# A change to a kernel

A Trainium2 kernel in raw Bass. Each change is traced through the code before it is run; then its result is given, and at the end why.

## The inputs

From the reference program:

~~~python
D_MODEL = 1024
BATCH = 1
SEQ = 256
DEPTH = 2
N_MIXERS = 2
SB_HEADS = 16
SB_HEAD_DIM = D_MODEL // SB_HEADS
Q_BLOCK = 128
RET_HEADS = 8
RET_QK_DIM = D_MODEL // RET_HEADS
RET_V_DIM = 2 * RET_QK_DIM
RET_CHUNK = 128
ROPE_BASE = 10000.0
N_EXPERTS = 16
N_GROUPS = 4
EXPERTS_PER_GROUP = N_EXPERTS // N_GROUPS
TOP_K = 2
D_EXPERT = D_MODEL // 2
N_SB = (DEPTH + 1) // 2
N_RET = DEPTH // 2
DEEPNORM_ALPHA = (2 * DEPTH) ** 0.25
DEEPNORM_BETA = (8 * DEPTH) ** -0.25
LN_EPS = 1e-5
DEPTH_2 = 1
SSM_WIDTH = D_MODEL // 2
SSM_GROUP = 16
SSM_GROUPS = SSM_WIDTH // SSM_GROUP
SSM_STATE = 64
DT_MIN = 1e-3
DT_MAX = 1e-1
ATTN_HEADS = 8
ATTN_KV_HEADS = 2
HEAD_DIM = 64
ATTN_WIDTH = ATTN_HEADS * HEAD_DIM
IDX_HEADS = 8
IDX_DIM = 32
TOPK_MAX = 256
ROPE_THETA = 10000.0
NEG_BIG = -1e30
PEER_HEADS = 8
PEER_KEYS = 128
PEER_EXPERTS = PEER_KEYS * PEER_KEYS
PEER_KEY_DIM = 128
PEER_TOPK = 16
PEER_CHUNK = 128
NORM_EPS = 1e-6
IN_WIDTH = sum(IN_SPLITS)
_drawn_inputs = setup_inputs
def setup_inputs(seed=0):
    out = dict(first_inputs(seed))
    for name, value in second_inputs(seed + 1).items():
        if name != "x":
            out[name + "_2"] = value
    return out
def setup_inputs(seed=0):
    import zlib
    import numpy as np
    out = dict(_drawn_inputs(seed))
    spreads = {}
    factors = {'ret_gn_g': 2.8,
     'a_re_2': 200.0,
     'norm_f_g_2': 22.945,
     'a_im_2': 30.376,
     'log_dt_2': 30.824,
     'b_re_2': 37.92,
     'b_im_2': 37.152,
     'c_re_2': 35.232,
     'c_im_2': 38.168}
    for name, (base, spread) in spreads.items():
        noise = np.random.default_rng([zlib.crc32(name.encode()), seed]).standard_normal(out[name].shape)
        drawn = base * np.exp(spread * noise) if base else spread * noise
        out[name] = __import__('jax').numpy.asarray(drawn.astype(out[name].dtype))
    for name, factor in factors.items():
        out[name] = (out[name] * factor).astype(out[name].dtype)
    return out
~~~

## The kernel

This version passes the check below. Parts that the changes do not touch are left out, as marked.

~~~python
from contextlib import ExitStack
import concourse.bass as bass
import numpy as np
from concourse import mybir
from concourse.alu_op_type import AluOpType as ALU
F32 = mybir.dt.float32
BF16 = mybir.dt.bfloat16
I32 = mybir.dt.int32
F32R = mybir.dt.float32r
U32 = mybir.dt.uint32
ACT = mybir.ActivationFunctionType
AX = mybir.AxisListType
P = 128
T = 256
TT = T // P
D = 1024
KD = D // P
CHUNK = 4096
COLS = CHUNK // KD
RING = 3
# ... lines 21 to 29 left out
GROUPS = 4
# ... lines 31 to 53 left out
class Core:
    def __init__(self, nc, ctx, inputs):
# ... lines 56 to 59 left out
        self.bank = ctx.enter_context(nc.psum_tensor("bank", [P, 8, 512], F32))
# ... lines 61 to 67 left out
        self.iota = self.consts[:, 6, :]
        self.x = self.sb("x", [P, TT, D])
        self.landed = [nc.alloc_semaphore(f"landed{s}") for s in range(RING)]
        self.chunk_used = nc.alloc_semaphore("chunk_used")
# ... lines 72 to 75 left out
    def sb(self, name, shape, dt=F32):
        return self.ctx.enter_context(self.nc.sbuf_tensor(name, shape, dt))
# ... lines 78 to 84 left out
class Chain:
    def __init__(self, eng, sem):
        self.eng, self.sem, self.n = eng, sem, 0
    def step(self, ins):
        self.n += 1
        ins.then_inc(self.sem, 1)
        return ins
    def settle(self):
        self.eng.wait_ge(self.sem, self.n)
    def do(self, ins):
        self.step(ins)
        self.settle()
# ... lines 97 to 103 left out
    K.fetched = max(K.fetched, upto)
def wait_chunk(pe, K, n):
    pe.wait_ge(K.landed[n % RING], 16 * (n // RING + 1))
def feature_product(pe, K, n, xT, bank0, slot=None, land=None):
# ... lines 108 to 116 left out
def token_product(pe, K, n, xT, banks, cols=COLS, kt=KD, start=True, stop=True):
    wait_chunk(pe, K, n)
    w = K.ring[:, n % RING, 0:kt * cols].rearrange("p (k c) -> p k c", k=kt)
    for tt in range(TT):
# ... lines 121 to 123 left out
    last.then_inc(K.chunk_used, 1)
class SplitProducts:
    Q = 4
    def __init__(self, K, scope, name, n0, x=None, x_done=False):
        split = lambda n, shape: scope.enter_context(K.nc.sbuf_tensor(f"{name}_{n}", [P] + shape, F32R))
        self.K, self.n0 = K, n0
        self.w_hi, self.w_lo = split("w_hi", [self.Q, KD * P]), split("w_lo", [self.Q, KD * P])
# ... lines 131 to 143 left out
    def low_x(self, dve):
        dve.wait_ge(self.x_high, 1)
        dve.tensor_tensor(self.x_lo[:], self.K.hT[:], self.x_hi[:].bitcast(F32), ALU.subtract).then_inc(self.x_low, 1)
# ... lines 147 to 157 left out
    def low(self, pool, n, by_columns):
        for q in range(self.Q):
            pool.wait_ge(self.hi_made, self.Q * (n - self.n0) + q + 1)
            pool.tensor_tensor(self.shaped(self.w_lo, q, by_columns), self.quarter(n, q, by_columns),
                               self.shaped(self.w_hi, q, by_columns).bitcast(F32), ALU.subtract).then_inc(self.lo_made, 1)
    def feature_product(self, pe, n, bank0):
        if not self.x_done:
            pe.wait_ge(self.x_low, 1)
        for q in range(self.Q):
            pe.wait_ge(self.lo_made, self.Q * (n - self.n0) + q + 1)
            out = self.K.bank[:, bank0 + q // 2, (q % 2) * T:(q % 2 + 1) * T]
            high, low = (self.shaped(w, q, True) for w in (self.w_hi, self.w_lo))
# ... lines 170 to 175 left out
        pe.sem_inc(self.K.chunk_used, 1)
    def token_quarter(self, pe, n, q, banks, x=None, part=0, start=True, stop=True):
        x_hi, x_lo = x or (self.x_hi, self.x_lo)
        pe.wait_ge(self.lo_made, self.Q * (n - self.n0) + q + 1)
        high, low = (self.shaped(w, q, False) for w in (self.w_hi, self.w_lo))
        for tt in range(TT):
# ... lines 182 to 187 left out
    def feature_step(self, pe, n, k, banks):
        if k == 0:
            pe.wait_ge(self.lo_made, self.Q * (n - self.n0 + 1))
        for q in range(self.Q):
            out = self.K.bank[:, banks[q], 0:T]
            high, low = (self.shaped(w, q, True)[:, k, :] for w in (self.w_hi, self.w_lo))
# ... lines 194 to 198 left out
    def retire(self, pe, n):
        pe.wait_ge(self.used, self.Q * (n - self.n0 + 1))
        pe.sem_inc(self.K.chunk_used, 1)
# ... lines 202 to 207 left out
    K.hT = sb("hT", [P, KD, T])
    K.mod = sb("mod", [P, 3 * D])
    K.ring = sb("ring", [P, RING, CHUNK])
    K.c_row = sb("c_row", [P, D])
    K.mods, K.mod_bias = sb("mods", [P, 4, MODS]), sb("mod_bias", [P, 4, MODS])
    K.ln_cols, K.cols = sb("ln_cols", [P, 2, 4, KD]), sb("cols", [P, 2, KD])
    K.router, K.router_b = sb("router", [P, KD, EXPERTS]), sb("router_b", [P, EXPERTS])
def split_buffers(K, scope):
    K.halves = scope.enter_context(K.nc.sbuf_tensor("halves", [P, 2, KD * T], F32R))
    K.x_hi, K.x_lo = (K.halves[:, i, :].rearrange("p (k t) -> p k t", k=KD) for i in range(2))
class Modulations:
    def __init__(self, K, scope, name, blocks, slots):
        self.K, self.blocks, self.slots = K, blocks, slots
        self.ring = scope.enter_context(K.nc.sbuf_tensor(f"{name}_mod_ring", [P, slots, D], F32))
# ... lines 222 to 224 left out
    def fetch(self, sp, first, last):
        for b in range(first, last):
# ... lines 227 to 229 left out
            sp.dma_start(self.ring[:, b % self.slots, :], self.K.A["ada_t"][row, p]).then_inc(self.landed[b % self.slots], 16)
# ... lines 231 to 245 left out
class GateRow:
    def __init__(self, K, name, row, banks):
        self.K, self.row, self.banks = K, row, banks
        self.column, self.diagonal, self.made, self.taken = (
            K.sem(f"{name}_gate_{s}") for s in ("column", "diagonal", "made", "taken"))
# ... lines 251 to 259 left out
    def tensor(self, pe):
        pe.wait_ge(self.diagonal, KD)
        for i in range(2):
            pe.matmul(self.K.bank[:, self.banks + i, :], self.K.ones_neg, self.diag[:, 4 * i:4 * i + 4, :], start=True,
                      stop=True).then_inc(self.made, 1)
    def scalar_take(self, act):
        for i in range(2):
            act.wait_ge(self.made, i + 1)
            act.activation(self.K.mod[:, 2 * D + i * 512:2 * D + (i + 1) * 512], self.K.bank[:, self.banks + i, :], ACT.Copy,
                           scale=-1.0).then_inc(self.taken, 1)
def occupy(pe, K, bank, times):
    for _ in range(times):
        pe.matmul(K.bank[:, bank, :], K.ident, K.consts[:, 0:4, :], start=True, stop=True)
def turn_tokens(pe, K, h, h_ready, turned):
    for tt in range(TT):
# ... lines 275 to 291 left out
    def __init__(self, K, scope, name, s, split=False, last=False, by_half=False):
        self.K, self.s, self.split, self.last, self.by_half = K, s, split, last, by_half
# ... lines 294 to 299 left out
    def tensor_turn(self, pe, tt, occupied=0):
        occupy(pe, self.K, 6, occupied)
        for half in range(2):
# ... lines 303 to 311 left out
        K, mine = self.K, slice(tt * P, (tt + 1) * P)
# ... lines 313 to 327 left out
        K, c, s, cols = self.K, self.c, self.s, slice(half * 512, (half + 1) * 512)
# ... lines 329 to 336 left out
        K, c, s = self.K, self.c, self.s
        dve.wait_ge(self.std_ready, tt + 1)
        c.do(dve.reciprocal(self.std[:, tt:tt + 1], self.std[:, tt:tt + 1]))
        for half in range(2):
# ... lines 341 to 344 left out
        K, c, mine = self.K, self.c, slice(tt * P, (tt + 1) * P)
# ... lines 346 to 355 left out
def affine_rows(sp, K, norm, g_row, b_row, rows_in):
    sp.dma_start(g_row, K.A["ln_g"][norm:norm + 1, :].to_broadcast([P, D])).then_inc(rows_in, 16)
    sp.dma_start(b_row, K.A["ln_b"][norm:norm + 1, :].to_broadcast([P, D])).then_inc(rows_in, 16)
def stick_breaking_stage(K):
    nc = K.nc
    n0 = START["sb_in"]
    W = T + P
    act_done, dve_done, q_zeroed, zeroed = (K.sem(f"sb_{s}") for s in ("act_done", "dve_done", "q_zeroed", "v_zeroed"))
    with ExitStack() as stage:
# ... lines 365 to 376 left out
        with ExitStack() as scope, nc.Block() as block:
            products = SplitProducts(K, scope, "sb_in", n0, (K.x_hi, K.x_lo), True)
            c_in, small_in, c_wide, turned, cols_ready, h_raw, h_made, x_high, x_low, bias_ready, chain = (
# ... lines 380 to 382 left out
            def _(sp):
                sp.dma_start(K.c_row[:], K.A["c_row"].to_broadcast([P, D])).then_inc(c_in, 16)
# ... lines 385 to 393 left out
            def _(pool):
# ... lines 395 to 397 left out
                for k in range(KD):
                    pool.wait_ge(x_high, k + 1)
                    pool.tensor_tensor(K.x_lo[:, k, :], K.hT[:, k, :], K.x_hi[:, k, :].bitcast(F32), ALU.subtract).then_inc(x_low, 1)
# ... lines 401 to 425 left out
            def empty(eng, i, done):
                def scaled(out, src, scale):
# ... lines 428 to 431 left out
                for j in range(6):
# ... lines 433 to 441 left out
                    eng.wait_ge(K.chunk_used, n0 + j + 1)
                    if 2 <= j < 4:
                        c = 4 * (j - 2) + 2 * i
                        scaled(kT[:, c:c + 2, :], src.rearrange("p (c t) -> p c t", c=2), 1.0).then_inc(done, 1)
# ... lines 446 to 458 left out
            def _(act):
# ... lines 460 to 463 left out
                act.dma_start(K.router_b[:], K.A["router_b"].to_broadcast([P, EXPERTS])).then_inc(K.small_loaded, 16)
# ... lines 465 to 473 left out
                for k in range(KD):
# ... lines 475 to 480 left out
                    act.activation(K.hT[:, k, :], K.hT[:, k, :], ACT.Identity,
                                   bias=K.mods[:, 0, 2 * k:2 * k + 1], scale=K.mods[:, 0, 2 * k + 1:2 * k + 2]).then_inc(h_made, 1)
                    act.wait_ge(h_made, k + 1)
# ... lines 484 to 486 left out
            def _(dve):
# ... lines 488 to 491 left out
                dve.sem_inc(bias_ready, 1)
# ... lines 493 to 499 left out
        with nc.Block() as block:
# ... lines 501 to 561 left out
            def _(act):
                act.preload_act_table_set("natural_log_exp_and_others")
                for i in range(SB_HEADS + 1):
                    if i < SB_HEADS:
# ... lines 566 to 570 left out
                        act.activation(zabs[:, i % NB, :], zabs[:, i % NB, :], ACT.Exp, scale=-1.0).then_inc(soft, 1)
# ... lines 572 to 574 left out
                    if h >= 0:
# ... lines 576 to 578 left out
                        act.activation(a_b[:, h % NB, :], sbank(h), ACT.Exp).then_inc(a_made, 1)
# ... lines 580 to 593 left out
        with ExitStack() as scope, nc.Block() as block:
# ... lines 595 to 603 left out
            def _(pe):
                def product(tt, dh):
# ... lines 606 to 611 left out
                    if tt == TT - 1:
                        pe.wait_ge(norm.y_made, 2 * tt + dh + 1)
                        pe.sem_inc(K.chunk_used, 1)
# ... lines 615 to 654 left out
def moe_stage(K, layer):
    nc = K.nc
    name = f"moe{layer}"
    n0, n_end = START[name], next_start(name)
    s_ = lambda s: K.sem(f"{name}_{s}")
    exp_ready, exp_made, group_ready, ranks_made, weights_ready, flag_ready = (
        s_(s) for s in ("exp_ready", "exp_made", "group", "ranks", "weights", "flag"))
    silu_done, prod_done, hidden_done, chain, spread, copied = (
        s_(s) for s in ("silu", "prod", "hidden", "dve", "spread", "copied"))
    with ExitStack() as stage:
# ... lines 665 to 667 left out
        y_hi = sb("y_hi", [P, GROUPS, D], F32R)
        with ExitStack() as dense:
            room = dense.enter_context(nc.sbuf_tensor(f"{name}_room", [P, EXPERTS * T], F32))
        slots_lo = sb("slots_lo", [P, KD, GROUPS * P], F32R)
        slots_hi = sb("slots_hi", [P, KD, GROUPS * P], F32R)
        h_hi, h_lo = (K.halves[:, i, :].rearrange("p (t d) -> p t d", t=TT) for i in range(2))
        y_lo = K.halves[:].rearrange("p i c -> p (i c)").rearrange("p (g d) -> p g d", g=GROUPS)
# ... lines 675 to 682 stand in the diff
        gated_s, hidden_s = sb("gated_s", [P, COLS]), sb("hidden_s", [P, COLS])
        slot_w = sb("slot_w", [P, EXPERTS])
        if norm.last:
            x_added, squared, hn_ready, hn_turned, hn_taken, gain_in = (
                s_(s) for s in ("x_added", "squared", "hn", "hn_turned", "hn_taken", "gain_in"))
            hn = room[:, 0:2 * D].rearrange("p (t d) -> p t d", t=TT)
            ss, rms_eps = sb("ss", [P, TT]), sb("rms_eps", [P, 1])
        Q = 4
        split = lambda n, shape: stage.enter_context(nc.sbuf_tensor(f"{name}_{n}", [P] + shape, F32R))
        w_hi, w_lo = split("w_hi", [Q, CHUNK // Q]), split("w_lo", [Q, CHUNK // Q])
        hid_hi, hid_lo = split("hid_hi", [4 * P]), split("hid_lo", [4 * P])
        lg, pr, ex = (sb(n, [P, TT, EXPERTS]) for n in ("lg", "pr", "ex"))
        pairs = sb("pairs", [P, TT * GROUPS, 6])
        col = sb("col", [P, 9, TT])
        grp = sb("grp", [P, 4, TT, GROUPS])
        group = sb("group", [P, TT, GROUPS])
        rank_in = sb("rank_in", [P, TT, GROUPS])
        order = sb("order", [P, GROUPS])
        flag = sb("flag", [P, 1], I32)
# ... lines 702 to 706 left out
        def route(dve, c):
# ... lines 708 to 712 left out
            c.do(dve.tensor_reduce(col[:, 0, :], lg[:], AX.X, ALU.max))
            dve.tensor_tensor(pr[:], lg[:], bc(col[:, 0, :], EXPERTS), ALU.subtract).then_inc(exp_ready, 1)
            dve.wait_ge(exp_made, 1)
            c.do(dve.tensor_reduce(col[:, 1, :], ex[:], AX.X, ALU.add))
            c.do(dve.reciprocal(col[:, 1, :], col[:, 1, :]))
            c.do(dve.tensor_tensor(pr[:], ex[:], bc(col[:, 1, :], EXPERTS), ALU.mult))
# ... lines 719 to 722 left out
            c.do(dve.tensor_reduce(grp[:, 0, :, :].rearrange("p t g -> p (t g)"), pairs[:], AX.X, ALU.max))
            c.do(dve.tensor_reduce(col[:, 2, :], grp[:, 0, :, :], AX.X, ALU.max))
            c.do(dve.tensor_tensor(grp[:, 1, :, :], grp[:, 0, :, :], bc(col[:, 2, :], GROUPS), ALU.is_ge))
            c.do(dve.tensor_tensor(grp[:, 2, :, :], grp[:, 1, :, :], order[:].unsqueeze(1).to_broadcast([P, TT, GROUPS]),
                                   ALU.mult))
# ... lines 728 to 733 stand in the diff
            c.step(dve.tensor_scalar(pr4, chosen, -NEG, NEG, ALU.mult, ALU.add))
            c.do(dve.tensor_tensor(lg4, lg4, chosen, ALU.mult))
            c.do(dve.tensor_tensor(lg[:], lg[:], pr[:], ALU.add))
            for tt in range(TT):
                c.step(dve.max(top[:, tt, :], lg[:, tt, :]))
            c.settle()
            for tt in range(TT):
                c.step(dve.max_index(top_i[:, tt, :], top[:, tt, :], lg[:, tt, :]))
# ... lines 742 to 765 stand in the diff
                                             col[:, 6 + m, tt:tt + 1], ALU.is_equal, ALU.mult))
# ... lines 767 to 774 stand in the diff
        def number(i, r):
            return r if i is None else PER_GROUP * i + (PER_GROUP + r)
        def chunk(i, r, m):
            if i is None:
                return max(3 * r - 1, 0) + m, 0
# ... lines 780 to 792 stand in the diff
                last.then_inc(gathered, 1)
            def spread_hot():
                pe.wait_ge(slots_l, KD)
                for g in range(GROUPS):
                    for tt in range(TT):
                        last = pe.transpose(K.bank[:, 4 + g // 2, (g % 2) * T + tt * P:(g % 2) * T + (tt + 1) * P],
                                            hot[:, tt, g, :].bitcast(F32), K.ident)
                last.then_inc(made, 1)
                pe.wait_ge(weights_ready, 1)
                for g in range(GROUPS):
                    mine = slice(g * PER_GROUP, (g + 1) * PER_GROUP)
                    for tt in range(TT):
                        last = pe.matmul(K.bank[:, 6, mine], hot[:, tt, g, :].bitcast(F32), comb[:, tt, mine], start=(tt == 0),
                                         stop=(tt == 1))
# ... lines 807 to 813 stand in the diff
                    for k in (2 * q, 2 * q + 1):
                        if i is None:
                            x_high, x_low = slots_hi[:, k, 0:P], slots_lo[:, k, 0:P]
                            if r == 0 and m == 0:
                                pe.wait_ge(slots_l, k + 1)
                        else:
                            x_high, x_low = (s[:, k, (i + 1) * P:(i + 2) * P] for s in (slots_hi, slots_lo))
                        cols = slice(k % 2 * COLS, (k % 2 + 1) * COLS)
                        pe.matmul(K.bank[:, m, :], x_high, high[:, cols], start=(k == 0), stop=False)
                        pe.matmul(K.bank[:, m, :], x_high, low[:, cols], start=False, stop=False)
# ... lines 824 to 842 left out
            def experts(i):
                for r in range(PER_GROUP):
# ... lines 845 to 852 left out
                    if i is None and r == 1:
                        pe.wait_ge(copied, 1)
                        pe.wait_ge(slot_taken, 1)
# ... lines 856 to 860 left out
                    if r < PER_GROUP - 1 and (i is not None or r):
                        if r == 1 and i is not None:
                            pe.wait_ge(y_low, i + 1)
# ... lines 864 to 881 left out
            pe.wait_ge(y_low, GROUPS)
# ... lines 883 to 889 left out
        def scalar_gathered(act):
            def high(c, after=None):
                at = n0 + c[0]
                for q in range(Q):
# ... lines 894 to 897 left out
                    act.activation(w_hi[:, q, :], K.ring[:, at % RING, q * CHUNK // Q:(q + 1) * CHUNK // Q],
                                   ACT.Copy).then_inc(hi_done, 1)
# ... lines 900 to 911 left out
                act.activation(gated_s[:], K.bank[:, 0, :], ACT.Silu).then_inc(silu_done, 1)
            def take(g, done):
                act.wait_ge(q_used, done)
# ... lines 915 to 920 stand in the diff
                act.wait_ge(made, 1)
                act.activation(hotT[:].rearrange("p g t -> p (g t)"), K.bank[:, 4:6, :].rearrange("p b c -> p (b c)"),
                               ACT.Copy).then_inc(copied, 1)
# ... lines 924 to 947 left out
            with act.Fori(0, GROUPS - 1) as i:
                experts(i)
            high((LAST_DOWN - 1, 0, None))
# ... lines 951 to 960 stand in the diff
                    dve.wait_ge(hi_done, Q * c[1] + (Q * c[0] + q + 1))
                    dve.tensor_tensor(w_lo[:, q, :], K.ring[:, at % RING, q * CHUNK // Q:(q + 1) * CHUNK // Q],
                                      w_hi[:, q, :].bitcast(F32), ALU.subtract).then_inc(lo_done, 1)
                    if after and q in after:
                        after[q]()
                dve.wait_ge(lo_done, Q * c[1] + (Q * c[0] + Q))
                dve.sem_inc(K.chunk_used, 1)
            def slots_low(k):
                dve.wait_ge(slots_h, k + 1)
                dve.tensor_tensor(slots_lo[:, k, :], K.bank[:, 2 + k % 6, :], slots_hi[:, k, :].bitcast(F32),
                                  ALU.subtract).then_inc(slots_l, 1)
            def take_low(g):
# ... lines 973 to 975 left out
                dve.tensor_tensor(rest, K.bank[:, 6:8, :].rearrange("p b c -> p (b c)"), high.bitcast(F32),
                                  ALU.subtract).then_inc(y_low, 1)
            def hidden_low(e):
                dve.wait_ge(hid_h, e)
                dve.tensor_tensor(hid_lo[:], K.bank[:, 4, :], hid_hi[:].bitcast(F32), ALU.subtract).then_inc(hid_l, 1)
            def make_hidden(i, r, e, c=None):
                c = c or chunk(i, r, 1)
                dve.wait_ge(q_used, Q * c[1] + (Q * c[0] + 2 * Q))
                dve.wait_ge(silu_done, e + 1)
                if i is not None or r:
# ... lines 986 to 995 stand in the diff
                dve.sem_inc(slot_taken, 1)
            def experts(i):
                for r in range(PER_GROUP):
                    e = number(i, r)
                    if r == 0 and i is not None:
                        low(chunk(i, -1, 2), {2: lambda: make_hidden(i, -1, PER_GROUP * i + (PER_GROUP - 1))})
                    if r == 1 and i is None:
                        low(chunk(i, r, 0), {1: lambda: make_hidden(None, 0, 0)})
                    elif r == 1:
                        low(chunk(i, r, 0), {2: lambda: take_low(i)})
                    elif r or i is not None:
                        low(chunk(i, r, 0))
                    low(chunk(i, r, 1), {1: lambda: hidden_low(e)} if i is not None or r else {2: lambda: take_weights()})
                    if r < PER_GROUP - 1 and (i is not None or r):
                        low(chunk(i, r, 2), {1: lambda: make_hidden(i, r, e)})
            experts(None)
            dve.sem_inc(calm, 1)
# ... lines 1013 to 1022 left out
        def tensor_dense(pe):
            def down(slot, land, e_parity, start, stop):
                pe.wait_ge(K.landed[slot], land)
                w = K.ring[:, slot, :].rearrange("p (k c) -> p k c", k=4)
                for tt in range(TT):
                    for k in range(4):
                        for dh in range(2):
                            last = pe.matmul(K.bank[:, 2 * tt + dh, :], hid[:, e_parity, k, tt * P:(tt + 1) * P],
                                             w[:, k, dh * 512:(dh + 1) * 512], start=(start and k == 0),
                                             stop=(stop and k == 3))
# ... lines 1033 to 1038 stand in the diff
            last.then_inc(made, 1)
            pe.wait_ge(wide_ready, 1)
            for n in range(EXPERTS // 2):
                if n >= 4:
# ... lines 1043 to 1067 left out
            pe.wait_ge(K.chunk_used, n_end)
            pe.sem_inc(norm.y_made, 2 * TT)
# ... lines 1070 to 1072 left out
        def scalar_dense(act):
            def silu_gate(e, gate_chunks):
                act.wait_ge(K.chunk_used, gate_chunks)
                for j in range(2):
# ... lines 1077 to 1082 stand in the diff
                act.wait_ge(spread, n + 1)
                act.activation(w_all[:, 2 * n:2 * n + 2, :], K.bank[:, n % 4, :].rearrange("p (e t) -> p e t", e=2),
                               ACT.Copy, scale=-1.0).then_inc(copied, 1)
            silu_gate(0, n0 + 1)
# ... lines 1087 to 1090 left out
        def vector_dense(dve, c):
            def make_hidden(e, parity, up_chunks):
                dve.wait_ge(K.chunk_used, up_chunks)
# ... lines 1094 to 1100 left out
                    dve.wait_ge(copied, 8)
                dve.wait_ge(prod_done, 2 * e + 2)
                w = w_all[:, e, :] if isinstance(e, int) else w_all[:, bass.ds(e, 1), :].rearrange("p o t -> p (o t)")
# ... lines 1104 to 1109 stand in the diff
                              K.ident[:, 0:EXPERTS].unsqueeze(2).to_broadcast([P, EXPERTS, T]),
                              ALU.mult).then_inc(wide_ready, 1)
            make_hidden(0, 0, n0 + 2)
# ... lines 1113 to 1116 left out
        with nc.Block() as block:
            @block.sync
            def _(sp):
                affine_rows(sp, K, 2 * layer, g_row, b_row, rows_in)
                LOOPS = (n_end - n0 - RING) // RING
                assert K.fetched == n0 + RING and (n_end - n0) % RING == 0
                with sp.Fori(0, LOOPS) as i:
                    for j in range(RING):
                        slot = (n0 + j) % RING
                        sp.wait_ge(K.chunk_used, RING * i + (n0 + j + 1))
                        sp.dma_start(K.ring[:, slot, :], K.A["stream"][RING * i + (n0 + RING + j)]).then_inc(K.landed[slot], 16)
                K.fetched = n_end
                fetch_chunks(sp, K, n_end + RING)
                if norm.last:
                    sp.dma_start(K.c_row[:], K.A["norm1_g"].to_broadcast([P, D])).then_inc(gain_in, 16)
                    sp.wait_ge(x_made, 8)
# ... lines 1133 to 1138 stand in the diff
                for tt, cols in pieces:
                    pool.tensor_tensor(K.x[:, tt, cols], K.x[:, tt, cols], g_row[:, cols], ALU.mult).then_inc(scaled, 1)
                for n, (tt, cols) in enumerate(pieces):
                    pool.wait_ge(scaled, n + 1)
                    pool.tensor_tensor(K.x[:, tt, cols], K.x[:, tt, cols], b_row[:, cols], ALU.add).then_inc(x_made, 1)
            @block.tensor
            def _(pe):
                for tt in range(TT):
                    for k in range(KD):
                        last = pe.transpose(K.bank[:, 4 + 2 * tt + k // 4, k % 4 * P:(k % 4 + 1) * P],
                                            K.hT[:, k, tt * P:(tt + 1) * P], K.ident)
                        if k % 4 == 3:
                            last.then_inc(h_turned, 1)
                pe.wait_ge(group_ready, 1)
                pe.matmul(K.bank[:, 1, 0:GROUPS], K.tri_neg, group[:, 0, :], start=True, stop=False)
                pe.matmul(K.bank[:, 1, 0:GROUPS], K.ones_neg, group[:, 1, :], start=False, stop=True)
# ... lines 1155 to 1161 stand in the diff
                    tensor_gathered(pe)
                with pe.Else():
                    tensor_dense(pe)
                if norm.last:
                    occupy(pe, K, 4, 10)
# ... lines 1167 to 1173 left out
            def _(act):
                def first_high(quarters):
                    for q in quarters:
                        act.activation(w_hi[:, q, :], K.ring[:, n0 % RING, q * CHUNK // Q:(q + 1) * CHUNK // Q],
                                       ACT.Copy).then_inc(hi_done, 1)
                act.activation(gated_s[:, 0:1], K.ident[:, 0:1], ACT.Exp)
                act.wait_ge(exp_ready, 1)
                act.activation(ex[:], pr[:], ACT.Exp).then_inc(exp_made, 1)
# ... lines 1182 to 1189 stand in the diff
                fits = act.value_load(flag[0:1, 0:1])
                with act.If(fits):
                    scalar_gathered(act)
# ... lines 1193 to 1210 left out
            def _(dve):
# ... lines 1212 to 1226 left out
                dve.wait_ge(x_made, 8)
# ... lines 1228 to 1238 left out
                if norm.last:
                    dve.wait_ge(rows_in, 64)
# ... lines 1241 to 1261 left out
def retention_stage(K):
    nc = K.nc
    n0 = START["ret_in"]
    CH, FROM = 16, 5
    s_ = lambda s: K.sem(f"ret_{s}")
    small_in, pos_in, turns_ready, trig_ready, chain = (s_(s) for s in ("small_in", "pos_in", "turns", "trig", "dve"))
    act_done, dve_done, swapped, rotated, wide = (s_(s) for s in ("act_done", "dve_done", "swapped", "rotated", "c_wide"))
    s_made, decayed, o_made, o_copied, gn_in, centred = (
        s_(s) for s in ("s_made", "decayed", "o_made", "o_copied", "gn_in", "centred"))
    var_ready, std_ready, out_ready, turned, x_high, x_low, rows_in = (
        s_(s) for s in ("var", "std", "out", "turned", "x_high", "x_low", "rows_in"))
    with ExitStack() as stage:
# ... lines 1274 to 1305 left out
        with nc.Block() as block:
            @block.sync
            def _(sp):
                sp.dma_start(pos, K.A["positions"].to_broadcast([P, T])).then_inc(pos_in, 16)
                sp.dma_start(freq[:], K.A["inv_freq"]).then_inc(pos_in, 16)
                sp.dma_start(decay[:], K.A["decay"]).then_inc(small_in, 16)
                sp.dma_start(rows, K.A["ret_gn_g"].to_broadcast([P, 2 * D])).then_inc(gn_in, 16)
# ... lines 1313 to 1324 left out
            def _(pe):
# ... lines 1326 to 1384 left out
                for j in range(12, CH):
# ... lines 1386 to 1398 left out
                    if part:
                        pe.sem_inc(norm.y_made, TT)
# ... lines 1401 to 1408 left out
            def _(act):
# ... lines 1410 to 1413 left out
                def deviations(group):
                    act.wait_ge(var_ready, group + 1)
# ... lines 1416 to 1425 left out
                for j in range(CH):
                    if j == FROM:
                        act.wait_ge(rotated, 8)
                        act.activation(K.bank[:, 6:8, :].rearrange("p b c -> p (b c)"), K.c_row[:], ACT.Copy).then_inc(wide, 1)
# ... lines 1430 to 1442 left out
                    if j < 12:
                        act.wait_ge(K.chunk_used, n0 + j + 1)
# ... lines 1445 to 1461 left out
            def _(dve):
# ... lines 1463 to 1487 left out
                def centre(hs):
# ... lines 1489 to 1493 left out
                    if hs[1] % 4 == 3:
                        dve.sem_inc(var_ready, 1)
# ... lines 1496 to 1500 left out
                    dve.sem_inc(centred, 2)
                def open_pair(p):
# ... lines 1503 to 1507 left out
                    for i, h in enumerate((2 * p, 2 * p + 1)):
# ... lines 1509 to 1512 left out
                        dve.sem_inc(out_ready, 1)
                def low_pair(p):
                    for h in (2 * p, 2 * p + 1):
                        dve.wait_ge(x_high, h + 1)
                        ks = slice(2 * h, 2 * h + 2)
                        dve.tensor_tensor(x_lo[:, ks, :], K.bank[:, 4 + h % 2, :].rearrange("p (k t) -> p k t", k=2),
                                          x_hi[:, ks, :].bitcast(F32), ALU.subtract).then_inc(x_low, 1)
# ... lines 1520 to 1522 left out
                for j in range(CH):
                    if j == 1:
                        dve.wait_ge(trig_ready, 1)
                    if j == FROM:
                        dve.wait_ge(wide, 1)
# ... lines 1528 to 1547 left out
                    if j == 12:
                        gate.vector(dve)
                        norm.start(dve)
                        dve.wait_ge(rows_in, 32)
                    if j in (13, 14):
                        affine(j - 13)
                    if j < 8:
                        dve.wait_ge(K.chunk_used, n0 + j + 1)
# ... lines 1556 to 1576 left out
def rms_norm_turn_stage(K, name, gain, before=None, load=None, room=None, out=None):
# ... lines 1578 to 1580 left out
    with ExitStack() as stage, nc.Block() as block:
# ... lines 1582 to 1586 left out
        def _(sp):
            sp.dma_start(g_row, K.A[gain].to_broadcast([P, D])).then_inc(row_in, 16)
# ... lines 1589 to 1608 left out
        def _(dve):
            c = Chain(dve, chain)
            c.do(dve.memset(eps[:], RMS_EPS))
            for tt in range(TT):
# ... lines 1613 to 1615 left out
                dve.sem_inc(ss_ready, 1)
# ... lines 1617 to 1627 left out
class Second:
    def __init__(self, K, scope, scan):
        self.K = K
        NT = S5_TILES
# ... lines 1632 to 1641 left out
        self.par, self.col = sb("s5_par", [P, 3, NT]), sb("s5_col", [P, 16, NT])
# ... lines 1643 to 1672 left out
def second_mixer_stage(K, S, queries):
    nc = K.nc
    NT = S5_TILES
    n_in, n_gates, n_glu, n_last, n_ssm, n_attn, n_out = (
        START[n] for n in ("in2", "gates", "w_glu", "last_gate", "ssm_up", "attn_up", "w_out2"))
    s_ = lambda s: K.sem(f"mix_{s}")
    unit_made, unit_taken, short_made, swapped, rotated, zeroed, chain = (
        s_(s) for s in ("unit_made", "unit_taken", "short_made", "swapped", "rotated", "zeroed", "dve"))
    angle_ready, angle_done, coef_ready, steps_ready, pool_chain, c_ready = (
        s_(s) for s in ("angle_ready", "angle_done", "coef", "steps", "pool", "c_ready"))
    abs_made = s_("abs")
    turns_made, frac_made, tab_done, bu_made, bu_used, s_ready, y_made, y_taken = (
        s_(s) for s in ("turns", "frac", "tab", "bu_made", "bu_used", "states", "y_made", "y_taken"))
    group_made, group_taken, gelu_done, sig_done, y_ready, gates_open, ssm_made, ssm_taken = (
        s_(s) for s in ("group_made", "group_taken", "gelu", "sig", "y_ready", "gates_open", "ssm_made", "ssm_taken"))
    idx_made, relu_done, score_ready, score_masked, pick_ready, pick_masked = (
        s_(s) for s in ("idx_made", "relu", "score", "score_masked", "pick", "pick_masked"))
    l_made, l_used, max_ready, exp_done, p_ready, p_turned, pT_ready, o_made, o_copied = (
        s_(s) for s in ("l_made", "l_used", "max", "exp", "p", "p_turned", "pT", "o_made", "o_copied"))
    attn_made, m_ready, m_turned, m_taken = (s_(s) for s in ("attn_made", "m", "m_turned", "m_taken"))
    out_made, x_added, squared, half_ready, std_made, norm_in, hn_ready, hn_turned, hn_high = (
        s_(s) for s in ("out_made", "x_added", "squared", "half_ready", "std", "norm_in", "hn", "hn_turned", "hn_high"))
# ... lines 1695 to 1710 left out
    C = lambda i: S.col[:, i, :]
# ... lines 1712 to 1715 left out
    with nc.Block() as block:
        @block.sync
        def _(sp):
# ... lines 1719 to 1721 left out
            sp.dma_start(norm_row[:], K.A["norm2_g"].to_broadcast([P, D])).then_inc(norm_in, 16)
            fetch_chunks(sp, K, next_start("w_out2") + RING)
        @block.gpsimd
        def _(pool):
            c = Chain(pool, pool_chain)
            pool.wait_ge(K.loaded, 32)
            pool.tensor_copy(S.steps[:, 0:P], K.iota).then_inc(steps_ready, 1)
            pool.tensor_scalar(S.steps[:, P:T], K.iota, float(P), None, ALU.add).then_inc(steps_ready, 1)
# ... lines 1730 to 1733 left out
            wide = lambda i: C(i).unsqueeze(2).to_broadcast([P, NT, 16])
# ... lines 1735 to 2129 left out
        def _(dve):
# ... lines 2131 to 2221 left out
            def weigh(n):
                tt, w = n // 4, (n // 4 + 1) * P
                dve.wait_ge(relu_done, n + 1)
                for r in range(2):
                    h = 2 * (n % 4) + r
                    x, wi = rel[:, n % 2, r, 0:w], S.wi[:, tt, h:h + 1]
                    if h == 0:
                        c.do(dve.tensor_scalar(score[:, tt, 0:w], x, wi, None, ALU.mult))
                        continue
                    last = dve.scalar_tensor_tensor(score[:, tt, 0:w], x, wi, score[:, tt, 0:w], ALU.mult, ALU.add)
                    if r == 0:
                        c.do(last)
                last.then_inc(score_ready, 1)
                dve.wait_ge(score_ready, n + 1)
# ... lines 2236 to 2374 left out
PK_HEADS = 8
PK = 128
TOP = 16
U_SLOTS = 3
V_SLOTS = 3
class ValueRoom:
    def __init__(self, K):
        self.K = K
    def row(self, scope, name, dt, width=D, side="right"):
        return scope.enter_context(self.K.nc.sbuf_tensor(f"peer_{name}", [P, width], dt, side=side))
# ... lines 2385 to 2394 left out
class ExpertKeys:
    HALVES = 3
    def __init__(self, K, stage, route):
        nc, self.K_A = K.nc, K.A
        self.H = stage.enter_context(nc.sbuf_tensor("H", [P, PK, T], F32))
        self.sel = stage.enter_context(nc.sbuf_tensor("sel", [P, 3, TT, P], F32))
        with ExitStack() as later:
            row = lambda n, w=D, dt=F32R: later.enter_context(nc.sbuf_tensor(f"peer_{n}", [P, w], dt))
            low, _, high = row("v_lo0"), row("v_slot2", D, F32), row("v_hi0")
# ... lines 2404 to 2415 left out
            sb("col", [P, 2, PK_HEADS]),
# ... lines 2417 to 2494 left out
def peer_stage(K, first, scores, scores_scope, h_hi, h_lo, h_scope, over, stage, route, out):
    nc = K.nc
    s_ = lambda s: K.sem(f"peer_{s}")
# ... lines 2498 to 2501 left out
    gelu_done, chain, exp_ready, exp_done = (s_(s) for s in ("gelu", "dve", "exp_ready", "exp_done"))
    idx_f, cand, val, idx, best, pos, part, part_f, col, selT = first.picking
    v_ready, v_low, used, summed, squared, x_added, h_ready, gain_in = (
        s_(s) for s in ("v_hi", "v_lo", "v_used", "summed", "squared", "x_added", "h_ready", "gain_in"))
# ... lines 2506 to 2520 left out
    hot = H[:, PK - 8:PK, :].rearrange("p n t -> p (n t)").rearrange("p (a k j) -> p a k j", a=PK_HEADS, j=TOP)
    halves_used = s_("halves_used")
    turned, selT_done, a_ready, b_ready, g_made, g_used, taken, ones_made = (
        s_(s) for s in ("turned", "selT", "a_ready", "b_ready", "g_made", "g_used", "taken", "ones"))
# ... lines 2525 to 2527 left out
    def early_tiles(eng, step, peeled=0):
# ... lines 2529 to 2535 left out
    with nc.Block() as block:
# ... lines 2537 to 2624 left out
        def _(pool):
            def low(n, i, land, halves=range(2)):
                pool.wait_ge(u_in[i], land)
                for half in halves:
                    pool.wait_ge(hi_made, 2 * n + (half + 1))
                    b = (2 * i + half) % HALVES
                    pool.tensor_tensor(u_lo[:, b, :, :], u[:, i, KD // 2 * half:KD // 2 * (half + 1), :],
                                       u_hi[:, b, :, :].bitcast(F32), ALU.subtract).then_inc(lo_made, 1)
# ... lines 2633 to 2697 left out
        def _(dve):
            c = Chain(dve, chain)
            c.step(dve.memset(eps[:], RMS_EPS))
            wide = lambda a: a.unsqueeze(2).to_broadcast([P, PK_HEADS, TOP])
# ... lines 2702 to 2811 left out
def program(nc, inputs, out):
    with ExitStack() as ctx:
        K = Core(nc, ctx, inputs)
        with ExitStack() as scope:
# ... lines 2816 to 2827 left out
            h_hi, h_lo = (h_scope.enter_context(nc.sbuf_tensor(f"peer_hn_{n}", [P, KD, T], F32R, side="right")) for n in ("hi", "lo"))
# ... lines 2829 to 2880 left out
    before = np.exp((n + 1.0 + P - 1.0 - m) * lg)
# ... lines 2882 to 2955 left out
~~~

## The check

Each version is built for the chip and then run in the instruction-level simulator with its race detector on. The run must end, and the outputs must be finite and agree with the reference within bounds. A version can fail by a data race, a semaphore race, a deadlock, NaN or inf, wrong values, a read of memory that it has not written, or a refusal by the build. The simulator fills memory that was never written with NaN and refuses most reads of bytes that still belong to an earlier tile.

## Change 1, to the kernel above

~~~diff
--- before.py
+++ after.py
@@ -675,8 +675,8 @@
         g_row, b_row = K.mod[:, D:2 * D], sb("b_row", [P, D])[:]
         norm = LayerNorm(K, stage, name, room[:, 2 * D:4 * D].rearrange("p (t d) -> p t d", t=TT), split=(layer == 0), last=(layer == 1))
         gate = GateRow(K, name, 2 * layer + 1, 2)
-        rows_in, scaled, x_made, h_turned, h_high, h_made, calm = (
-            s_(s) for s in ("rows_in", "scaled", "x_made", "h_turned", "h_high", "h_made", "calm"))
+        rows_in, scaled, x_made, h_turned, h_high, h_made, calm, hot_ready, first_lo = (
+            s_(s) for s in ("rows_in", "scaled", "x_made", "h_turned", "h_high", "h_made", "calm", "hot_ready", "first_lo"))
         hot = sb("hot", [P, TT, GROUPS, P], F32R)
         hotT = sb("hotT", [P, GROUPS, T], F32R)
         eq = sb("eq", [P, TT, P])
@@ -728,6 +728,26 @@
             c.do(dve.tensor_reduce(col[:, 3, :], grp[:, 2, :, :], AX.X, ALU.max))
             dve.tensor_tensor(group[:], grp[:, 2, :, :], bc(col[:, 3, :], GROUPS), ALU.is_equal).then_inc(group_ready, 1)
             dve.wait_ge(group_ready, 1)
+            low_halves(dve, (0, 2))
+            dve.wait_ge(ranks_made, 1)
+            c.step(dve.tensor_reduce(col[:, 7, 0:1], K.bank[:, 3, 0:GROUPS], AX.X, ALU.min))
+            c.do(dve.tensor_tensor(rank_in[:], K.bank[:, 1:1 + TT, 0:GROUPS], group[:], ALU.mult))
+            dve.tensor_scalar(flag[:], col[:, 7, 0:1], -float(P), None, ALU.is_ge).then_inc(flag_ready, 1)
+            c.do(dve.tensor_reduce(col[:, 8, :], rank_in[:], AX.X, ALU.add))
+            c.do(dve.tensor_scalar(col[:, 8, :], col[:, 8, :], -1.0, -1.0, ALU.mult, ALU.add))
+            for tt in range(TT):
+                c.step(dve.tensor_scalar(eq[:, tt, :], K.iota, col[:, 8, tt:tt + 1], None, ALU.is_equal))
+            c.settle()
+            for tt in range(TT):
+                dve.tensor_tensor(hot[:, tt, :, :], eq[:, tt, :].unsqueeze(1).to_broadcast([P, GROUPS, P]),
+                                  group[:, tt, :].unsqueeze(2).to_broadcast([P, GROUPS, P]), ALU.mult).then_inc(hot_ready, 1)
+            dve.wait_ge(flag_ready, 1)
+        def low_halves(dve, numbers):
+            for n in numbers:
+                half = (slice(None), n // 2, slice(n % 2 * 512, (n % 2 + 1) * 512))
+                dve.wait_ge(h_high, n + 1)
+                dve.tensor_tensor(h_lo[half], K.bank[:, 4 + n, :], h_hi[half].bitcast(F32), ALU.subtract).then_inc(h_made, 1)
+        def weigh(dve, c):
             chosen = group[:].rearrange("p t g -> p (t g)").unsqueeze(2).to_broadcast([P, TT * GROUPS, PER_GROUP])
             lg4 = lg[:].rearrange("p t (g e) -> p (t g) e", e=PER_GROUP)
             pr4 = pr[:].rearrange("p t (g e) -> p (t g) e", e=PER_GROUP)
@@ -742,24 +762,11 @@
             dve.tensor_tensor(col[:, 4, :], top[:, :, 1], top[:, :, 0], ALU.subtract).then_inc(exp_ready, 1)
             c.settle()
             c.do(dve.tensor_copy(top_f[:], top_i[:]))
-            for n in range(4):
-                half = (slice(None), n // 2, slice(n % 2 * 512, (n % 2 + 1) * 512))
-                dve.wait_ge(h_high, n + 1)
-                dve.tensor_tensor(h_lo[half], K.bank[:, 4 + n, :], h_hi[half].bitcast(F32), ALU.subtract).then_inc(h_made, 1)
-            dve.wait_ge(ranks_made, 1)
-            c.step(dve.tensor_reduce(col[:, 7, 0:1], K.bank[:, 3, 0:GROUPS], AX.X, ALU.min))
-            c.do(dve.tensor_tensor(rank_in[:], K.bank[:, 1:1 + TT, 0:GROUPS], group[:], ALU.mult))
-            dve.tensor_scalar(flag[:], col[:, 7, 0:1], -float(P), None, ALU.is_ge).then_inc(flag_ready, 1)
-            c.do(dve.tensor_reduce(col[:, 8, :], rank_in[:], AX.X, ALU.add))
-            c.do(dve.tensor_scalar(col[:, 8, :], col[:, 8, :], -1.0, -1.0, ALU.mult, ALU.add))
-            for tt in range(TT):
-                c.step(dve.tensor_scalar(eq[:, tt, :], K.iota, col[:, 8, tt:tt + 1], None, ALU.is_equal))
-            dve.wait_ge(flag_ready, 1)
+        def combine(dve, c):
             dve.wait_ge(exp_made, 2)
             c.do(dve.tensor_scalar(col[:, 6, :], col[:, 5, :], 1.0, None, ALU.add))
             c.do(dve.reciprocal(col[:, 6, :], col[:, 6, :]))
             c.do(dve.tensor_tensor(col[:, 7, :], col[:, 5, :], col[:, 6, :], ALU.mult))
-        def combine(dve, c):
             for tt in range(TT):
                 for m in range(2):
                     c.step(dve.tensor_scalar(pick[:, m, :], K.iota[:, 0:EXPERTS], top_f[:, tt, m:m + 1],
@@ -767,8 +774,8 @@
                 c.settle()
                 c.do(dve.tensor_tensor(comb[:, tt, 0:EXPERTS], pick[:, 0, :], pick[:, 1, :], ALU.add))
             dve.sem_inc(weights_ready, 1)
-        made, spread_w, slot_taken, hot_ready, wide_ready, gathered, slots_h, slots_l, y_low = (
-            s_(s) for s in ("made", "spread_w", "slot_taken", "hot_ready", "wide", "gathered", "slots_h", "slots_l", "y_low"))
+        made, spread_w, slot_taken, wide_ready, gathered, slots_h, slots_l, y_low = (
+            s_(s) for s in ("made", "spread_w", "slot_taken", "wide", "gathered", "slots_h", "slots_l", "y_low"))
         hi_done, lo_done, q_used, turned, hid_h, hid_l, taken = (
             s_(s) for s in ("hi", "lo", "q_used", "turned", "hid_h", "hid_l", "taken"))
         LAST_DOWN = n_end - 1 - n0
@@ -780,13 +787,15 @@
             return 3 * (PER_GROUP + r) - 1 + m, 3 * PER_GROUP * i
         def tensor_gathered(pe):
             pe.sem_inc(q_used, Q)
-            pe.wait_ge(hot_ready, TT)
-            pe.wait_ge(h_made, 4)
             for k in range(KD):
+                if k % 4 == 0:
+                    pe.wait_ge(h_made, 2 + k // 2)
                 if k >= 6:
                     pe.wait_ge(slots_h, k - 5)
                     pe.wait_ge(slots_l, k - 5)
                 for tt in range(TT):
+                    if k == 0:
+                        pe.wait_ge(hot_ready, tt + 1)
                     for n, half in enumerate((h_hi, h_lo)):
                         last = pe.matmul(K.bank[:, 2 + k % 6, :], half[:, tt, k * P:(k + 1) * P], hot[:, tt, :, :],
                                          start=(tt == 0 and n == 0), stop=(tt == 1 and n == 1))
@@ -807,7 +816,10 @@
                 last.then_inc(spread_w, 1)
             def quarters(c, product):
                 for q in range(Q):
-                    pe.wait_ge(lo_done, Q * c[1] + (Q * c[0] + q + 1))
+                    if c == (0, 0):
+                        pe.wait_ge(first_lo, q + 1)
+                    else:
+                        pe.wait_ge(lo_done, Q * c[1] + (Q * c[0] + q + 1))
                     product(q, w_hi[:, q, :], w_lo[:, q, :]).then_inc(q_used, 1)
             def up_product(i, r, m):
                 def product(q, high, low):
@@ -915,6 +927,9 @@
                 out = y_hi[:, g, :] if isinstance(g, int) else y_hi[:, bass.ds(g, 1), :].rearrange("p o d -> p (o d)")
                 act.activation(out, K.bank[:, 6:8, :].rearrange("p b c -> p (b c)"), ACT.Copy).then_inc(taken, 1)
             for k in range(KD):
+                if k == 4:
+                    act.wait_ge(exp_ready, 2)
+                    act.activation(col[:, 5, :], col[:, 4, :], ACT.Exp).then_inc(exp_made, 1)
                 act.wait_ge(gathered, k + 1)
                 act.activation(slots_hi[:, k, :], K.bank[:, 2 + k % 6, :], ACT.Copy).then_inc(slots_h, 1)
             def take_hot():
@@ -951,10 +966,8 @@
             high((LAST_DOWN, 0, None), {1: lambda: hidden_high(EXPERTS)})
             take(GROUPS - 1, Q * (LAST_DOWN + 2))
         def vector_gathered(dve, c_):
-            for tt in range(TT):
-                dve.tensor_tensor(hot[:, tt, :, :], eq[:, tt, :].unsqueeze(1).to_broadcast([P, GROUPS, P]),
-                                  group[:, tt, :].unsqueeze(2).to_broadcast([P, GROUPS, P]), ALU.mult).then_inc(hot_ready, 1)
-            combine(dve, c_)
+            low_halves(dve, (1, 3))
+            weigh(dve, c_)
             def low(c, after=None):
                 at = n0 + c[0]
                 for q in range(Q):
@@ -986,10 +999,12 @@
                     dve.wait_ge(turned, e)
                 w = slot_w[:, e:e + 1] if isinstance(e, int) else slot_w[:, bass.ds(e, 1)]
                 dve.scalar_tensor_tensor(hidden_s[:], K.bank[:, 1, :], w, gated_s[:], ALU.mult, ALU.mult).then_inc(hidden_done, 1)
-            def two_slots(q):
-                slots_low(2 * q)
-                slots_low(2 * q + 1)
-            low((0, 0), {q: lambda q=q: two_slots(q) for q in range(Q)})
+            for k in range(KD):
+                slots_low(k)
+            combine(dve, c_)
+            dve.wait_ge(first_lo, Q)
+            dve.sem_inc(lo_done, Q)
+            dve.sem_inc(K.chunk_used, 1)
             def take_weights():
                 dve.wait_ge(spread_w, 1)
                 c_.do(dve.tensor_copy(slot_w[:], K.bank[:, 6, 0:EXPERTS]))
@@ -1033,6 +1048,7 @@
                 last.then_inc(K.chunk_used, 1)
             gate.tensor(pe)
             pe.wait_ge(gate.taken, 2)
+            pe.wait_ge(first_lo, Q)
             pe.wait_ge(weights_ready, 1)
             for tt in range(TT):
                 last = pe.transpose(K.bank[:, 1, tt * P:(tt + 1) * P], comb[:, tt, :], K.ident)
@@ -1077,6 +1093,8 @@
                     if not (isinstance(e, int) and e == 0):
                         act.wait_ge(prod_done, 2 * e - 1 + j)
                     act.activation(gated[:, j, :], K.bank[:, 4 + j, :], ACT.Silu).then_inc(silu_done, 1)
+            act.wait_ge(exp_ready, 2)
+            act.activation(col[:, 5, :], col[:, 4, :], ACT.Exp).then_inc(exp_made, 1)
             gate.scalar_diagonal(act)
             gate.scalar_take(act)
             for n in range(EXPERTS // 2):
@@ -1104,6 +1122,7 @@
                 dve.tensor_tensor(hid[:, parity, :, :], prod[:], w.unsqueeze(1).to_broadcast([P, 4, T]),
                                   ALU.mult).then_inc(hidden_done, 1)
             dve.sem_inc(calm, 1)
+            weigh(dve, c)
             combine(dve, c)
             dve.wait_ge(made, 1)
             dve.tensor_tensor(diag[:], K.bank[:, 1, 0:T].unsqueeze(1).to_broadcast([P, EXPERTS, T]),
@@ -1133,6 +1152,10 @@
                     affine_rows(sp, K, 2 * layer + 1, g_row, b_row, rows_in)
             @block.gpsimd
             def _(pool):
+                for q in range(Q):
+                    pool.wait_ge(hi_done, q + 1)
+                    pool.tensor_tensor(w_lo[:, q, :], K.ring[:, n0 % RING, q * CHUNK // Q:(q + 1) * CHUNK // Q],
+                                       w_hi[:, q, :].bitcast(F32), ALU.subtract).then_inc(first_lo, 1)
                 pool.wait_ge(rows_in, 32)
                 pool.wait_ge(calm, 1)
                 pieces = [(tt, slice(c, c + 256)) for tt in range(TT) for c in range(0, D, 256)]
@@ -1155,7 +1178,7 @@
                 pe.matmul(K.bank[:, 2, 0:GROUPS], K.tri_neg, group[:, 1, :], start=True, stop=True)
                 pe.matmul(K.bank[:, 3, 0:GROUPS], K.ones_neg, group[:, 0, :], start=True, stop=False)
                 pe.matmul(K.bank[:, 3, 0:GROUPS], K.ones_neg, group[:, 1, :], start=False, stop=True).then_inc(ranks_made, 1)
-                occupy(pe, K, 0, 4)
+                occupy(pe, K, 0, 1)
                 pe.wait_ge(flag_ready, 1)
                 fits = pe.value_load(flag[0:1, 0:1])
                 with pe.If(fits):
@@ -1182,8 +1205,6 @@
                 for n in range(4):
                     act.wait_ge(h_turned, n + 1)
                     act.activation(h_hi[:, n // 2, n % 2 * 512:(n % 2 + 1) * 512], K.bank[:, 4 + n, :], ACT.Copy).then_inc(h_high, 1)
-                act.wait_ge(exp_ready, 2)
-                act.activation(col[:, 5, :], col[:, 4, :], ACT.Exp).then_inc(exp_made, 1)
                 act.wait_ge(K.landed[n0 % RING], 16 * (n0 // RING + 1))
                 first_high((0, 1, 2, 3))
                 act.wait_ge(flag_ready, 1)
~~~

### Trace

1. Hunks in order.
 - 675: new semaphores `hot_ready` (moved) and `first_lo`.
 - 728: `route` now does `low_halves(dve, (0, 2))`, ranks, flag, `eq` and `hot`. `low_halves` and `weigh` are split out.
 - 742: the old four-half loop and flag work go. `combine` takes the `exp_made` 2 wait and `col` 6 and 7.
 - 767: `hot_ready` leaves the later list.
 - 780: `tensor_gathered` waits `h_made` 2 at k=0 and 4 at k=4, and `hot_ready` tt+1 at k=0. It writes banks 2 + k % 6.
 - 807: chunk (0, 0) waits `first_lo`, not `lo_done`.
 - 915: the second Exp moves into the gathered scalar path at k=4.
 - 951: `vector_gathered` starts with `low_halves(dve, (1, 3))`, then `weigh`.
 - 986: `slots_low(k)` for eight k, `combine`, then `lo_done` += Q and `chunk_used` += 1.
 - 1033, 1077, 1104: the dense path gets a `first_lo` wait, the Exp, and `weigh`.
 - 1133: GpSimd makes `w_lo` for the first chunk.
 - 1155, 1182: one `occupy`; the Exp before the branch goes.

2. Names and builder. `hot_ready` and `first_lo` are made before any use. `route` calls `low_halves`, a sibling definition that exists by the time `route` runs. `c == (0, 0)` on chunk tuples: for i None, `chunk` gives (max(3*r - 1, 0) + m, 0), and only r=0, m=0 gives (0, 0). For i not None the first element is at least 8, so the comparison ends there. No builder fault shows.

3. GpSimd low part. For q = 0..3 it waits `hi_done` q + 1, reads the ring slot and `w_hi`, and writes `w_lo`. All operands are SBUF, which GpSimd may access, and `SplitProducts.low` already uses this form. ScalarE waits `K.landed` before `first_high`, so `hi_done` covers the ring landing too. Slot reuse: VectorE does `wait_ge(first_lo, Q)` before `sem_inc(K.chunk_used, 1)`, so the refill cannot meet the GpSimd read. Overwriting `w_hi` or `w_lo` for the next chunk could meet a GpSimd access only if TensorE skipped `first_lo`, but each quarter product waits q + 1. The later VectorE writes of `w_lo` also follow VectorE's own `first_lo` wait.

4. `lo_done` goes from 0 to 4 in one step. Chunk 1 waits 5 to 8, produced by `low` on the same engine. Counts agree.

5. Exp order in the gathered path. ScalarE at k=4 needs `exp_ready` 2, which `weigh` posts before any `slots_low`. `weigh` is on VectorE after `low_halves(1, 3)`, which needs only `h_high` 2 and 4, both given before the branch. TensorE at k=6 waits `slots_h` 1 and `slots_l` 1: ScalarE takes slots 0 to 3 before its Exp, and VectorE reaches slot 0 after `weigh`. `combine` waits `exp_made` 2 after the eight slots, and ScalarE has passed k=4 by then. No cycle. In the dense path ScalarE waits `exp_ready` 2; VectorE posts `calm` and runs `weigh` with no visible wait on the ScalarE gate work, so that is satisfied as well.

6. `hot` data. `eq` is settled by `c.settle()` before both `hot` writes. `hot_ready` comes from the VectorE writes themselves, and TensorE waits 1 for tt=0 and 2 for tt=1 at k=0, which also covers later k.

7. Which banks hold the turned h? The transposes go to `4 + 2 * tt + k // 4`: tt=0 fills banks 4 and 5, tt=1 fills 6 and 7. Half n is bank 4 + n: n=0 is token tile 0, columns 0..511; n=1 is tile 0, columns 512..1023; n=2 and n=3 are the same for tile 1. Products k=0..3 read columns 0..511 of both tiles, so halves 0 and 2 are enough as data operands. Products k=4..7 need halves 1 and 3, and the k=4 wait for `h_made` 4 supplies them.

8. Are the output banks free as well? In `tensor_gathered` the output is `K.bank[:, 2 + k % 6, :]`.
 - k=0: bank 2. k=1: bank 3. The flag and rank reads of banks 1 to 3 are settled before `hot` is written, and `hot_ready` orders them.
 - k=2: bank 4, half 0. The VectorE read completed with `h_made` 2. The ScalarE read finished before it through `h_high`.
 - k=3: bank 5, half 1. ScalarE's `h_high` 2 preceded `h_high` 3, which VectorE awaited for half 2, so the ScalarE read is ordered. The VectorE read for `h_lo` of half 1 is not in `low_halves(dve, (0, 2))`.
 - k=4: bank 6. k=5: bank 7. Both come after `h_made` 4.
 - k=6 and 7: banks 2 and 3 again, guarded by `slots_h` and `slots_l`.

9. The bank 5 reader is in `vector_gathered`: `low_halves(dve, (1, 3))`, whose n=1 trip runs `dve.tensor_tensor(h_lo[half], K.bank[:, 4 + n, :], ...)` on bank 5, making `h_made` 3. The writer is four matmuls at k=3 (tt 0 and 1, `h_hi` and `h_lo`), the first with `start=True`. Does any wait put the read first? At k=0 TensorE has `wait_ge(h_made, 2 + 0)`, which halves 0 and 2 fill. `k % 4 == 0` is false at k=1, 2, 3. `k >= 6` is false. `hot_ready` 2 and `flag_ready` are posted before VectorE enters its branch, thus before the read. TensorE's next wait tied to `h_made` 3 or 4 comes at k=4, after the k=3 products have been issued.

10. Could the reverse order exist, the write before the read? VectorE waits only `h_high` n + 1 before it; no TensorE completion is awaited there. So the pair is unordered both ways. The old code closed this with `pe.wait_ge(h_made, 4)` ahead of the whole loop. Omitted VectorE lines before the branch cannot help, since the read itself lies inside the branch and TensorE's waits in the printed loop are complete.

11. Consequence on the chip. Both accesses cover all four quadrants of bank 5. The Trainium skill's PSUM page says that a TensorE write and a VectorE read of one bank and quadrant must be ordered by software, and that overlapping ones raise an error. If the write lands first, `h_lo` half 1 becomes a gathered product minus `h_hi`. The usual timing may favour VectorE, since twelve matmuls precede k=3, but timing is not an order.

12. Remaining places. `spread_hot` writes banks 4 and 5 only after `slots_l` reaches KD. In dense, bank 5 is written from expert gates; the visible dense path never reads h halves 1 and 3. `occupy(pe, K, 0, 1)` only changes delay. Nothing else opens.

13. Weighing: there is no deadlock or builder refusal in the printed lines. The missing order on bank 5, between TensorE's k=3 product and VectorE's half-1 subtraction, is present whenever the gathered branch is taken. Values may still come out right on one schedule, but a race detector should report the unordered pair first. The forecast is a data race on PSUM bank 5.

Verdict before the run: it fails with a data race (chance of passing: 7 in 100).

### Result

The version failed with a data race.

~~~text
PsumBankConflict: PSUM bank conflict (core 0): PE WRITE(bank) and the earlier DVE READ(bank) both use PSUM bank 5, partitions 0-31, and nothing orders them: the earlier instruction is DVE instruction #228 and engine PE is only synchronized with DVE instructions through #227.
Prior Instruction I-4634 : DVE TensorTensor wait:S[moe0_h_high]>=2 out=[dt.float32r@halves_set+2560:[[4096, 128], [1, 512]]] in=[dt.float32@bank_set+2560:[[4096, 128], [1, 512]], dt.float32@halves_set+512:[[4096, 128], [1, 512]]] op=AluOpType.subtract  update:S[moe0_h_made]++1
Current Instruction I-2040 :  PE Matmult out=[dt.float32@bank_set+2560:[[4096, 128], [1, 512]]] in=[dt.float32r@moe0_hot_set:[[1024, 128], [1, 512]], dt.float32r@halves_set+384:[[4096, 128], [1, 128]]] start_tensor_calc=True stop_tensor_calc=False tile_size=(128, 128) tile_position=(0, 0) 
~~~

## Trying a fix

Steps 8 to 10 found this. DVE #228 reads `bank_set+2560`, bank 5, with `moe0_h_high>=2`: half 1. PE's `halves_set+384` is k=3; PE is ordered only through #227. Before k=3 it must await `h_made` 3; k=4 is too late, k=0 would undo the split.

~~~diff
--- before.py
+++ after.py
@@ -791,4 +791,6 @@
                 if k % 4 == 0:
                     pe.wait_ge(h_made, 2 + k // 2)
+                elif k == 3:
+                    pe.wait_ge(h_made, 3)
                 if k >= 6:
                     pe.wait_ge(slots_h, k - 5)
~~~

The third `h_made` increment comes from the half-1 subtraction itself, so its bank 5 read precedes the k=3 matmuls; banks 6 and 7 stay behind `h_made` 4. VectorE reaches that increment needing only `h_high`, so no cycle arises, and no count or space changes. The detector stopped at the first conflict; a fault in the unseen dense lines, the moved Exp or the GpSimd low part could still show, which keeps the chance below certainty. Chance of passing: 84 in 100.

The patched version passed the check.

The pass confirms that waiting for `h_made` 3 at k=3 orders bank 5; no run was made on a chip. The patch cures the fault with no surplus order: k=0 to 2 still start early, and only k=3 gives up its overlap with the half-1 read. "k=0 would undo the split" overstates: a wait for 3 there would keep 4 at k=4.

## Why change 1 failed

The Trainium skill's page "PSUM — Partial Sum Buffer" decides it: accesses of two engines to one bank and quadrant must be ordered by software, whatever data each needs. Before the change, `pe.wait_ge(h_made, 4)` ahead of the whole loop put all four half reads first. On a chip an overlap raises `PSUM_COLLISION`, and a matmul landing first would give a wrong `h_lo`.

The trace in hindsight. Steps 8 to 10 decided it, and they hold. The twelve matmuls before k=3 recount as three k values times four.

Step 3 rested partly on left-out lines: the printed text omits those in `high` that guard the reuse of `w_hi`. The dense check in step 12 used only its visible part.

The patched version's pass settles the doubts about the `exp_ready` and `exp_made` order, the `first_lo` and `lo_done` counts and the GpSimd subtraction, for the checker on the branch that the run took. Which branch that was is certain only for `moe0`, where the failing message shows the gathered path.

To carry over. When one wait ahead of a loop is split into staged waits, check at each trip both the data read and the bank overwritten: an output bank may still have a reader whose data that trip does not need.
